# A change to a kernel

A Trainium2 kernel in raw Bass. Each change is traced through the code before it is run; then its result is given, and at the end why.

## The inputs

From the reference program:

~~~python
D_MODEL = 1024
BATCH = 1
SEQ = 256
DEPTH = 1
N_META = 16
S5_WIDTH = D_MODEL // 2
S5_GROUP = 16
S5_GROUPS = S5_WIDTH // S5_GROUP
S5_STATE = 64
DT_MIN = 1e-3
DT_MAX = 1e-1
M_HEADS = 4
M_DK = D_MODEL // 8
M_DV = D_MODEL // 4
M_QK_WIDTH = M_HEADS * M_DK
M_V_WIDTH = M_HEADS * M_DV
M_CHUNK = 64
CONV_WIDTH = 4
D_FF = 4 * D_MODEL
ALPHA = (2.0 * DEPTH) ** 0.25
BETA = (8.0 * DEPTH) ** -0.25
LN_EPS = 1e-5
IN_SIZES = (S5_WIDTH, M_QK_WIDTH, M_QK_WIDTH, M_V_WIDTH, M_V_WIDTH, M_HEADS, M_HEADS, D_MODEL, D_MODEL)
IN_WIDTH = sum(IN_SIZES)
F_GATE_OFFSET = S5_WIDTH + 2 * M_QK_WIDTH + 2 * M_V_WIDTH + M_HEADS
MIX_WIDTH = D_MODEL
MOBA_HEAD_DIM = 64
MOBA_WIDTH = MIX_WIDTH // 2
MOBA_HEADS = MOBA_WIDTH // MOBA_HEAD_DIM
MOBA_BLOCK = 256
MOBA_TOPK = 3
MOBA_Q_CHUNK = 64
GDN_HEAD_DIM = 128
GDN_WIDTH = MIX_WIDTH - MOBA_WIDTH
GDN_HEADS = GDN_WIDTH // GDN_HEAD_DIM
GDN_CONV = 4
GDN_CHUNK = 64
N_GROUPS = 4
EXPERTS_PER_GROUP = 8
EXPERT_TOPK = 2
RMS_EPS = 1e-6
def setup_inputs(seed=0):
    out = dict(first_inputs(seed))
    for name, value in second_inputs(seed + 1).items():
        if name != "x":
            out[name + "_2"] = value
    return out
def setup_inputs(seed=0):
    import zlib
    import numpy as np
    out = dict(_drawn_inputs(seed))
    spreads = {}
    factors = {'qk_conv_b': 4.526,
     's5_lambda_re': 8.0,
     's5_lambda_im': 5.262,
     's5_b_re': 3.906,
     's5_b_im': 4.082,
     's5_c_re': 3.799,
     's5_c_im': 3.537,
     'm_norm_g': 2.924,
     'final_norm_2': 2.859}
    for name, (base, spread) in spreads.items():
        noise = np.random.default_rng([zlib.crc32(name.encode()), seed]).standard_normal(out[name].shape)
        drawn = base * np.exp(spread * noise) if base else spread * noise
        out[name] = __import__('jax').numpy.asarray(drawn.astype(out[name].dtype))
    for name, factor in factors.items():
        out[name] = (out[name] * factor).astype(out[name].dtype)
    return out
~~~

## The kernel

This version passes the check below. Parts that the changes do not touch are left out, as marked.

~~~python
from contextlib import ExitStack
import math
import concourse.bass as bass
from concourse import mybir
FP32 = mybir.dt.float32
FP32R = mybir.dt.float32r
I32 = mybir.dt.int32
ALU = mybir.AluOpType
ACT = mybir.ActivationFunctionType
AX = mybir.AxisListType
P = 128
D = 1024
KT = D // P
SEQ = 256
META = 16
LEN = META + SEQ
TT = SEQ // P
CHUNK = 16
NCH = LEN // CHUNK
S5W, GRP, STATE = 512, 16, 64
NST = (S5W // GRP) * STATE // P
UT = S5W // P
HEADS, DK, DV = 4, 128, 256
# ... lines 24 to 27 left out
NE, EG, NG, EF = 32, 8, 4, 256
SLOTS = 4
# ... lines 30 to 39 left out
def stream_plan():
    plan = [("u", 0, 1)]
    plan += [("qk", i, 1) for i in range(2)]
    plan += [("v", i, 1) for i in range(2)]
    plan += [("o", i, 1) for i in range(2)]
    plan += [("g", i, 1) for i in range(3)]
    plan += [("glu", i, 2) for i in range(2)]
    plan += [("g", 3, 1)]
    plan += [("mout", i, 1) for i in range(2)]
    plan += [("wo", i, 1) for i in range(2)]
# ... lines 50 to 56 stand in the diff
    return plan
STREAM = stream_plan()
CHUNK_AT = {(n, i): at for at, (n, i, _) in enumerate(STREAM)}
def loaded_count(at):
    return 16 * sum(d for k, (_, _, d) in enumerate(STREAM[:at + 1]) if k % SLOTS == at % SLOTS)
def bank_plan():
    order = [("prow", 0), ("prow", 1)] + [("xT", t) for t in range(KT)] + [("lam", 0)]
    order += [("u", t) for t in range(UT)] + [("bT", 0), ("bT", 1), ("cT", 0), ("cT", 1)]
    order += [("bu", k) for k in range(2 * NST)]
    order += [("qk", t) for t in range(8)] + [("i", 0), ("f", 0)]
    order += [("v", k) for k in range(6)] + [("o", k) for k in range(4)]
    order += [("g", t) for t in range(8)]
    order += [("y", t) for t in range(UT)] + [("g", t) for t in range(8, 12)] + [("z", t) for t in range(KT)] + [("gm", 0)]
    for h in range(HEADS):
        order += [("ms", h), ("s", h)]
    order += [("h", k) for k in range(2 * HEADS)] + [("g", t) for t in range(12, 16)]
    order += [("oT", t) for t in range(KT)]
    order += [("ym", t) for t in range(KT)] + [("wo", k) for k in range(4)] + [("h1T", t) for t in range(KT)]
    first = plan_from(order, {})
    uses = {}
    for bank, _ in first.values():
        uses[bank] = uses.get(bank, 0) + 1
# ... lines 79 to 89 stand in the diff
    order += [("wout", k) for k in range(4)] + [("x3T", t) for t in range(KT)] + [("rt", 0), ("rt", 1), ("cum", 0), ("comb", 0)] + [("sT", b) for b in range(4)]
    second = plan_from(order, uses)
    return {**first, **second}
def plan_from(order, uses):
    uses, plan = dict(uses), {}
    for k, name in enumerate(order):
        bank = k % 8
        plan[name] = (bank, uses.get(bank, 0))
        uses[bank] = uses.get(bank, 0) + 1
    return plan
BANK = bank_plan()
def build(nc, a):
    ctx = ExitStack()
    with ctx:
# ... lines 104 to 109 left out
        S = Sems()
        ring = sb("weight_ring", [P, SLOTS, 4096])
        tokA = sb("tokA", [P, TT, D])
        tokB = sb("tokB", [P, TT, D])
        with nc.sbuf_tensor("split", [P, 15360], FP32R) as split:
            pass
        hT = sb("hT", [P, KT, LEN])
# ... lines 117 to 121 left out
        XR = sb("state_region", [P, 2 * NST * LEN])
# ... lines 123 to 126 left out
        ident = sb("ident", [P, P])
# ... lines 128 to 153 left out
        X = XR[:].rearrange("p (c i s n) -> p c i s n", c=2, i=NST, s=CHUNK)
# ... lines 155 to 176 left out
        bcL = XR[:, 4608:4608 + 2 * D].rearrange("p (c n) -> p c n", c=2)
# ... lines 178 to 190 left out
        def bank(*name):
            return ps[BANK[name][0]]
        def slot(name, i, cols):
            return ring[:, CHUNK_AT[name, i] % SLOTS, :].rearrange("p (k n) -> p k n", n=cols)
# ... lines 195 to 200 left out
        gz = vR[:, 1024:2048].rearrange("p (t n) -> p t n", t=TT)
# ... lines 202 to 205 left out
        Tm = convR[:, 0:1024].rearrange("p (q n) -> p q n", q=8)
        Tt = convR[:, 1024:2048].rearrange("p (q n) -> p q n", q=8)
# ... lines 208 to 236 left out
        mv = col(6)
# ... lines 238 to 247 left out
        comb = col(2 * NE)
# ... lines 249 to 254 left out
        def full(*name):
            return S[f"bank{BANK[name][0]}_full"], 1
        def filled(*name):
            return S[f"bank{BANK[name][0]}_full"], BANK[name][1] + 1
        def read(*name):
            return S[f"bank{BANK[name][0]}_read"], 1
        def drained(*name):
            return S[f"bank{BANK[name][0]}_read"], BANK[name][1] + 1
        @block.sync
        def _(sp):
            def w_rows(w, k0, nk, c0, nc_):
                return w[k0 * P:(k0 + nk) * P, c0:c0 + nc_].rearrange("(k p) n -> p k n", p=P)
            w_in, w2 = a["w_in"][0], a["w_in_2"][0]
            def dram(name, i):
# ... lines 269 to 289 left out
                if name == "gz":
                    return [w_rows(w2, 0, KT, C2_GZ, 512)]
                if name == "mv":
# ... lines 293 to 295 left out
            def chunk_used(at):
# ... lines 297 to 302 left out
                    return filled({"glu": "z", "mout": "ym"}.get(name, name), 4 * i + 3)
                if name == "v":
# ... lines 305 to 311 stand in the diff
                    sp.wait_ge(*chunk_used(at - SLOTS))
                srcs = dram(name, i)
                size = 4096 // len(srcs)
                for k, src in enumerate(srcs):
                    dst = ring[:, at % SLOTS, k * size:(k + 1) * size].rearrange("p (k n) -> p k n", n=512)
                    sp.dma_start(dst, src).then_inc(S[f"slot{at % SLOTS}_loaded"], 16)
# ... lines 318 to 345 left out
            def load_ffn(j, q):
                s = (base + q) % SLOTS
                sp.dma_start(ring[:, s, 0:2048].rearrange("p (k n) -> p k n", n=256),
                             wup[bass.ds(j, 1)].squeeze(0)).then_inc(S[f"slot{s}_loaded"], 16)
                sp.dma_start(ring[:, s, 2048:4096].rearrange("p (k n) -> p k n", n=D),
                             wdn[bass.ds(j, 1)].squeeze(0)).then_inc(S[f"slot{s}_loaded"], 16)
# ... lines 352 to 364 left out
            def load_gate_up(e, q):
                s = (base + 2 * q) % SLOTS
                for c, w in enumerate((wg, wu)):
                    sp.dma_start(ring[:, s, 2048 * c:2048 * c + 2048].rearrange("p (k n) -> p k n", n=EF),
                                 w[bass.ds(e, 1)].squeeze(0)).then_inc(S[f"slot{s}_loaded"], 16)
            def load_down(e, q):
                s = (base + 2 * q + 1) % SLOTS
                sp.dma_start(ring[:, s, 0:2048].rearrange("p (k n) -> p k n", n=D),
                             wd[bass.ds(e, 1)].squeeze(0)).then_inc(S[f"slot{s}_loaded"], 16)
# ... lines 374 to 393 left out
            for t in range(TT):
                sp.wait_ge(S["out_ready"], t + 1)
                sp.dma_start(a["out"][0, t * P:(t + 1) * P, :], tokB[:, t, :]).then_inc(S["out_written"], 16)
            sp.wait_ge(S["out_written"], 16 * TT)
        @block.tensor
        def _(pe):
            def free(*name):
                b, n = BANK[name]
                if n:
                    pe.wait_ge(S[f"bank{b}_read"], n)
                return ps[b]
            def arrived(name, i):
                at = CHUNK_AT[name, i]
                pe.wait_ge(S[f"slot{at % SLOTS}_loaded"], loaded_count(at))
# ... lines 408 to 411 left out
            def project_tok(o, w, xT, nk, n0, n1):
                for k in range(nk):
                    last = nc.tensor.matmul(o, xT[:, k, n0:n1], w[:, k, :], start=(k == 0), stop=(k == nk - 1))
                return last
            pe.wait_ge(S["const_ready"], 1)
            pe.wait_ge(S["prow_loaded"], PROW_DMAS * 16)
            for c, n in ((0, P), (1, NROW1)):
                o = free("prow", c)
                nc.tensor.transpose(o[:, 0:n], prow[0:n, c, :], ident[0:n, 0:n]).then_inc(*full("prow", c))
# ... lines 421 to 435 left out
            for t in range(UT):
                o = free("u", t)
                project_T(o[:, 0:LEN], slot("u", 0, 512), t * P, hT, KT, 0, LEN).then_inc(*full("u", t))
# ... lines 439 to 460 left out
            for t in range(8):
# ... lines 462 to 464 left out
                project_T(o[:, 0:LEN], slot("qk", t // 4, 512), (t % 4) * P, hT, KT, 0, LEN).then_inc(*full("qk", t))
# ... lines 466 to 473 left out
            for k in range(6):
# ... lines 475 to 478 left out
                project_tok(o[0:n1 - n0, :], slot("v", k // 3, 512), hT, KT, n0, n1).then_inc(*full("v", k))
            for k in range(4):
# ... lines 481 to 484 left out
                project_tok(o[:, :], slot("o", k // 2, 512), hT, KT, n0, n1).then_inc(*full("o", k))
# ... lines 486 to 580 left out
            pe.sem_inc(S["ffn_down"], 1)
# ... lines 582 to 615 left out
            for c, name in enumerate(("ga", "gb")):
                o = free(name, 0)
                for k in range(KT):
                    last = nc.tensor.matmul(o[0:GH, 0:SEQ], wif2[:, k, 4 * c:4 * c + 4], hT[:, k, 0:SEQ],
                                            start=(k == 0), stop=(k == KT - 1))
                last.then_inc(*full(name, 0))
            for t in range(12):
                if t % 4 == 0:
                    arrived("gqkv", t // 4)
                o = free("gqkv", t)
                project_T(o[:, 0:SEQ], slot("gqkv", t // 4, 512), (t % 4) * P, hT, KT, 0, SEQ)\
# ... lines 627 to 629 left out
            for m in range(TT):
                nc.tensor.transpose(o[:, 4 * m:4 * m + 4], rows[:, 3, m * P:(m + 1) * P], ident[0:GH, 0:GH])
                last = nc.tensor.transpose(o[:, 8 + 4 * m:12 + 4 * m], rows[:, 4, m * P:(m + 1) * P], ident[0:GH, 0:GH])
            last.then_inc(*full("Gc", 0))
            for t in range(8):
                if t % 4 == 0:
                    arrived("mqk", t // 4)
                o = free("mqk", t)
                project_T(o[:, 0:SEQ], slot("mqk", t // 4, 512), (t % 4) * P, hT, KT, 0, SEQ)\
                    .then_inc(*full("mqk", t))
            for t in range(4):
                pe.wait_ge(S["gsq_ready"], t + 1)
# ... lines 642 to 652 stand in the diff
                for h in range(GH):
                    last = nc.tensor.transpose(o[:, h * P:(h + 1) * P], gconv[:, 8 + h, m * P:(m + 1) * P], ident[:])
                last.then_inc(*full("vk", m))
# ... lines 656 to 667 left out
            def scores(h):
                b = MD * (h % 2)
                qh, kh = mq[b:b + MD, h // 2, :], mq[b:b + MD, 4 + h // 2, :]
                o = free("sc", h)
                nc.tensor.matmul(o[:, 0:P], qh[:, 0:P], kh[:, 0:P], start=True, stop=True)
                nc.tensor.matmul(o[:, P:P + SEQ], qh[:, P:SEQ], kh, start=True, stop=True).then_inc(*full("sc", h))
            def probs_T(h):
                pe.wait_ge(S["probs_ready"], h + 1)
                o = free("pT", h)
                for c in range(3):
                    last = nc.tensor.transpose(o[:, c * P:(c + 1) * P], pm[:, h % 2, c * P:(c + 1) * P], ident[:])
                last.then_inc(*full("pT", h))
            def attend(h):
                b = MD * (h % 2)
                pe.wait_ge(*drained("pT", h))
                o = free("av", h)
                w = pTs[:, h % 2, :]
                nc.tensor.matmul(o[b:b + MD, 0:SEQ], mval[:, 0, h * MD:(h + 1) * MD], w[:, 0:SEQ], start=True, stop=False)
                nc.tensor.matmul(o[b:b + MD, P:SEQ], mval[:, 1, h * MD:(h + 1) * MD], w[:, SEQ:SEQ + P],
                                 start=False, stop=True).then_inc(*full("av", h))
            def diag(h, m):
# ... lines 689 to 694 stand in the diff
                        pe.wait_ge(S["T_ready"], 2 * lv - 1 + half)
                    else:
                        pe.wait_ge(S["T_init"], 1)
                    o = free("X", lv, half)
                    for q in range(4):
                        h, m = 2 * half + q // 2, q % 2
                        last = nc.tensor.matmul(o[:, q * P:(q + 1) * P], diag(h, m), Tm[:, 4 * half + q, :],
                                                start=True, stop=True)
                    last.then_inc(*full("X", lv, half))
# ... lines 704 to 709 stand in the diff
                    for q in range(4):
                        g = 4 * half + q
                        last = nc.tensor.matmul(o[:, q * P:(q + 1) * P], Tt[:, g, :], Xb[:, g, :], start=True, stop=True)
                    last.then_inc(*full("Z", lv, half))
                    o = free("ZT", lv, half)
                    for q in range(4):
                        g = 4 * half + q
# ... lines 717 to 722 stand in the diff
            attend(MH - 1)
            pe.wait_ge(S["T_ready"], 2 * LEVELS)
            pe.wait_ge(*drained("vk", 1))
            o = free("U1", 0)
            for h in range(GH):
                last = nc.tensor.matmul(o[:, h * P:(h + 1) * P], Tt[:, 2 * h, :], vb[:, 0, h, :], start=True, stop=True)
# ... lines 729 to 736 left out
            for h in range(GH):
                last = nc.tensor.matmul(o[:, h * P:(h + 1) * P], Tt[:, 2 * h + 1, :], vb[:, 1, h, :], start=True, stop=True)
# ... lines 739 to 751 left out
            for b in range(2):
                o = free("obT", b)
                for q in range(4):
                    h, m = 2 * b + q // 2, q % 2
                    last = nc.tensor.transpose(o[:, q * P:(q + 1) * P], ob[:, m, h, :], ident[:])
                last.then_inc(*full("obT", b))
            pe.wait_ge(*drained("obT", 1))
            for k in range(4):
                if k % 2 == 0:
                    arrived("wout", k // 2)
                o = free("wout", k)
                project_tok(o[:, :], slot("wout", k // 2, 512), mix2T, KT, (k % 2) * P, (k % 2 + 1) * P)\
                    .then_inc(*full("wout", k))
            transposed("x3T", 4)
            for m in range(TT):
                o = free("rt", m)
                project_tok(o[:, 0:NG + NE], wr, hT, KT, m * P, (m + 1) * P).then_inc(*full("rt", m))
# ... lines 769 to 777 left out
            o = free("comb", 0)
# ... lines 779 to 782 left out
            last.then_inc(*full("comb", 0))
            for c in range(BLOCKS // 2):
                o = free("sT", c)
                for q in range(4):
                    last = nc.tensor.transpose(o[:, q * P:(q + 1) * P], ptok[:, q % 2, 2 * c + q // 2, :], ident[:])
                last.then_inc(*full("sT", c))
            pe.wait_ge(*drained("sT", BLOCKS // 2 - 1))
            def gather(b):
                for k in range(KT):
                    for m in range(TT):
                        last = nc.tensor.matmul(ps[6 + k // 4][:, (k % 4) * CAP:(k % 4 + 1) * CAP],
                                                tokB[:, m, k * P:(k + 1) * P], ptok[:, m, b, :],
                                                start=(m == 0), stop=(m == TT - 1))
# ... lines 796 to 804 left out
            def hidden_T(it, e):
                pe.wait_ge(S["hidden_ready"], it * EG + (e + 1))
                for k in range(2):
                    last = nc.tensor.transpose(ps[2 + e % 2][:, k * CAP:(k + 1) * CAP], hid[:, e % 2, k * P:(k + 1) * P],
                                               ident[:])
                last.then_inc(S["hidT_full"], 1)
            def down(it, e):
                if e == 0:
                    pe.wait_ge(S["yg_ready"], it + 1)
                pe.wait_ge(S["hidT_split"], it * EG + (e + 1))
                for k in range(2):
                    pe.wait_ge(S["dn_split"], it * (2 * EG) + (2 * e + k + 1))
                    for n in range(2):
                        last = three(ps[4 + n][:], lambda h: hidTs[:, e % 2, h, k * CAP:(k + 1) * CAP],
                                     lambda h: dns2[:, k, h, 512 * n:512 * n + 512],
                                     e == 0 and k == 0, e == EG - 1 and k == 1)
                    last.then_inc(S["dn_used"], 1)
# ... lines 822 to 829 left out
            def block_of_tokens(it, is_last):
                pe.wait_ge(S["xg_split"], it + 1)
                for e in range(EG):
# ... lines 833 to 835 left out
                    if e >= 2:
                        down(it, e - 2)
# ... lines 838 to 840 left out
                        put_back(0)
                    if e == 3:
# ... lines 843 to 852 stand in the diff
            block_of_tokens(turns, True)
            pe.wait_ge(S["yg_ready"], turns + 2)
# ... lines 855 to 860 left out
        def _(act):
            n_act = [0]
            def link(ins):
                n_act[0] += 1
                ins.then_inc(S["act_chain"], 1)
                act.wait_ge(S["act_chain"], n_act[0])
# ... lines 867 to 870 left out
            for t in range(TT):
                act.dma_start(tokA[:, t, :], a["x"][0, t * P:(t + 1) * P, :]).then_inc(S["x_loaded"], 16)
# ... lines 873 to 939 left out
            A(tokB[:], tokB[:], ACT.Sigmoid).then_inc(S["osig_ready"], 1)
            act.wait_ge(S["conv_ready"], 1)
            sig = rawR[:, 0:8 * LEN]
            A(sig, convR[:], ACT.Sigmoid).then_inc(S["silu_ready"], 1)
# ... lines 944 to 948 left out
            for t in range(KT):
# ... lines 950 to 952 left out
                A(zsig[:, t % 2, :], bank("z", t)[:, SEQ:2 * SEQ], ACT.Sigmoid).then_inc(S["zsig_ready"], 1)
# ... lines 954 to 970 left out
            def up_hi(it, q):
                s = (base + q) % SLOTS
                act.wait_ge(S[f"slot{s}_loaded"], it * 32 + (first[q % SLOTS] + 32 * (q // SLOTS)))
# ... lines 974 to 979 left out
            for t in range(KT):
                act.wait_ge(*filled("h1T", t))
                A(hT[:, t, 0:SEQ], bank("h1T", t)[:, 0:SEQ], ACT.Identity, bias=pcol[:, 1, 56 + t:57 + t],
                  scale=pcol[:, 1, 48 + t:49 + t]).then_inc(*read("h1T", t))
                act.wait_ge(*drained("h1T", t))
                A(xs[:, HI, t, :], hT[:, t, 0:SEQ], ACT.Copy).then_inc(S["x_hi"], 1)
# ... lines 986 to 1001 left out
                    relu_and_hi(it, q, True)
            for q in range(SLOTS):
# ... lines 1004 to 1011 stand in the diff
            def normed_T(name, c0):
                for t in range(KT):
                    act.wait_ge(*filled(name, t))
                    A(hT[:, t, 0:SEQ], bank(name, t)[:, 0:SEQ], ACT.Copy, scale=pcol[:, 1, c0 + t:c0 + t + 1])\
# ... lines 1016 to 1021 left out
            A(rows[:, 4, 0:SEQ], bank("gb", 0)[0:GH, 0:SEQ], ACT.Sigmoid).then_inc(*read("gb", 0))
# ... lines 1023 to 1036 left out
            for g in range(3):
                act.wait_ge(S["gpre_ready"], g + 1)
                A(gsig[:, 4 * g:4 * g + 4, :], gconv[:, 4 * g:4 * g + 4, :], ACT.Sigmoid).then_inc(S["gsilu_ready"], 1)
# ... lines 1040 to 1042 left out
            copy_mqk(2, 8)
            for t in range(4):
                act.wait_ge(*filled("nq", t))
# ... lines 1046 to 1054 stand in the diff
                act.wait_ge(S["dlog_ready"], h + 1)
                A(dec[:, h % 2, 0:384], dec[:, h % 2, 0:384], ACT.Exp).then_inc(S["dec_ready"], 1)
            def copy_X(lv, half):
                act.wait_ge(*filled("X", lv, half))
                A(Xb[:, 4 * half:4 * half + 4, :].rearrange("p q n -> p (q n)"), bank("X", lv, half)[:], ACT.Copy)\
                    .then_inc(*read("X", lv, half))
# ... lines 1061 to 1070 left out
            def copy_av(h):
                b = MD * (h % 2)
                act.wait_ge(*filled("av", h))
                A(mix2T[b:b + MD, h // 2, :], bank("av", h)[b:b + MD, 0:SEQ], ACT.Copy).then_inc(*read("av", h))
            for lv in range(LEVELS):
                copy_X(lv, 0)
                copy_X(lv, 1)
                if lv:
# ... lines 1079 to 1084 stand in the diff
            copy_av(MH - 1)
            act.wait_ge(*filled("U1", 0))
            A(U[:, 0, :, :].rearrange("p h n -> p (h n)"), bank("U1", 0)[:], ACT.Copy).then_inc(*read("U1", 0))
# ... lines 1088 to 1107 left out
            def hi_gate_up(it, e, i):
                s = (base + 2 * e) % SLOTS
                if i == 0:
                    act.wait_ge(S[f"slot{s}_loaded"], it * 128 + (first[2 * (e % 2)] + 32 * (e // 2)))
# ... lines 1112 to 1115 left out
            def hi_down(it, e):
                s = (base + 2 * e + 1) % SLOTS
                act.wait_ge(S[f"slot{s}_loaded"], it * 64 + (first[2 * (e % 2) + 1] + 16 * (e // 2)))
                for i in range(2):
                    act.wait_ge(S["dn_used"], it * (2 * EG) + (2 * e + i + 1))
                    A(dns2[:, i, HI, :], ring[:, s, i * D:(i + 1) * D], ACT.Copy).then_inc(S["dn_hi"], 1)
# ... lines 1122 to 1134 left out
            act.sem_inc(S["gu_used"], 4)
            act.sem_inc(S["dn_used"], 2)
# ... lines 1137 to 1141 left out
            def block_of_tokens(it, is_last):
                for e in range(EG):
                    more = not (is_last and e == EG - 1)
                    for i in range(4):
                        if i == 3:
                            act.wait_ge(S["gu_used"], it * (4 * EG) + (4 * e + 8))
                            A(sg[:, e % 2, :], ps[e % 2][:, 0:EF], ACT.Sigmoid).then_inc(S["sg_ready"], 1)
                        if more:
                            hi_gate_up(it, e + 1, i)
                    if e >= 1:
                        hi_hidden(it, e - 1)
# ... lines 1153 to 1161 stand in the diff
            with act.Fori(0, turns) as it:
                block_of_tokens(it, False)
            block_of_tokens(turns, True)
            mean_square(3)
        @block.vector
        def _(dve):
            V = nc.vector
            n_dve = [0]
            def step(ins):
                n_dve[0] += 1
                ins.then_inc(S["dve_chain"], 1)
            def settle():
                dve.wait_ge(S["dve_chain"], n_dve[0])
            def link(ins):
                step(ins)
                settle()
            def stt(out, in0, scalar, in1, op0, op1):
                return V.scalar_tensor_tensor(out=out, in0=in0, scalar=scalar, in1=in1, op0=op0, op1=op1)
            def layer_stats(rows_, k):
# ... lines 1181 to 1183 left out
                settle()
# ... lines 1185 to 1191 left out
                settle()
                link(V.reciprocal(rstd[:, 0:3] if len(rows_) == 3 else rstd[:, 0:2],
                                  std[:, 0:3] if len(rows_) == 3 else std[:, 0:2]))
            link(V.memset(mv, 1.0))
# ... lines 1196 to 1198 left out
            layer_stats([(tokA[:, 0, :], P), (tokA[:, 1, :], P), (meta, META)], 1)
            for m in range(TT):
                step(V.tensor_scalar(tokA[:, m, :], tokA[:, m, :], mv3[:, m, 0:1], rstd[:, m:m + 1],
                                     ALU.subtract, ALU.mult))
            settle()
# ... lines 1204 to 1211 left out
            V.tensor_tensor(zr.rearrange("p (a b) -> p a b", a=2), lre.rearrange("p (a b) -> p a b", a=2),
                            ldt[:].unsqueeze(2).broadcast_to([NST, 2, STATE]), ALU.mult).then_inc(S["zr_ready"], 1)
# ... lines 1214 to 1371 left out
            for h in range(HEADS):
                b = h % 2
                dve.wait_ge(*filled("ms", h))
                M = bank("ms", h)[:, 0:SEQ]
# ... lines 1376 to 1410 left out
            for k in range(2 * HEADS):
                h, m = k // 2, k % 2
                part = hm[:, m, h * DV:(h + 1) * DV]
# ... lines 1414 to 1416 left out
            V.tensor_tensor(hm, hm, tokB[:], ALU.mult).then_inc(S["gated_ready"], 1)
# ... lines 1418 to 1425 left out
            for k in range(4):
                m, n = k % 2, k // 2
                dve.wait_ge(*filled("wo", k))
                part = tokA[:, m, 512 * n:512 * n + 512]
                stt(part, part, ALPHA, bank("wo", k)[:], ALU.mult, ALU.add).then_inc(*read("wo", k))
            for k in range(4):
                dve.wait_ge(*drained("wo", k))
            def normalised(count, k):
# ... lines 1434 to 1443 left out
                settle()
# ... lines 1445 to 1455 left out
            for t in range(KT):
                dve.wait_ge(S["x_hi"], t + 1)
                lo(xs[:, LO, t, :], hT[:, t, 0:SEQ], xs[:, HI, t, :]).then_inc(S["x_split"], 1)
# ... lines 1459 to 1480 left out
            for m in range(TT):
                for n in range(2):
                    part = tokA[:, m, 512 * n:512 * n + 512]
                    step(V.tensor_tensor(part, part, ps[4 + 2 * m + n][:], ALU.add))
            settle()
# ... lines 1486 to 1496 stand in the diff
                for m in range(TT):
                    ins = V.tensor_scalar(tokB[:, m, :], tokA[:, m, :], rstd[:, m:m + 1], None, ALU.mult)
# ... lines 1499 to 1503 left out
            V.tensor_tensor_scan(rows[:, 3, 0:SEQ], rowone[:].broadcast_to([GH, SEQ]), rows[:, 1, 0:SEQ], 0.0, ALU.mult, ALU.add)\
                .then_inc(S["decay_rows_ready"], 1)
            for g in range(3):
                dve.wait_ge(*drained("gqkv", 4 * g + 3))
                for tap in range(4):
# ... lines 1509 to 1515 left out
                    settle()
            dve.wait_ge(*filled("Gc", 0))
            V.tensor_copy(gc, bank("Gc", 0)[:, 0:16]).then_inc(*read("Gc", 0))
            for g in range(3):
                dve.wait_ge(S["gsilu_ready"], g + 1)
                V.tensor_tensor(gconv[:, 4 * g:4 * g + 4, :], gconv[:, 4 * g:4 * g + 4, :], gsig[:, 4 * g:4 * g + 4, :],
                                ALU.mult).then_inc(S["gconv_ready"], 1)
            for q in range(8):
                step(V.tensor_copy(Tm[:, q, :], ident[:]))
                ins = V.tensor_copy(Tt[:, q, :], ident[:])
                ins.then_inc(S["T_init"], 1) if q == 7 else step(ins)
            for t in range(4):
                dve.wait_ge(*drained("nq", t))
                n2 = gsq[:, 2 * t:2 * t + 2, :]
# ... lines 1530 to 1538 stand in the diff
                for h in range(GH):
                    ins = V.tensor_scalar(vb[:, m, h, :], bank("vk", m)[:, h * P:(h + 1) * P],
                                          gc[:, 8 + 4 * m + h:9 + 4 * m + h], None, ALU.mult)
                    if h == GH - 1:
                        ins.then_inc(*read("vk", m))
                    else:
                        step(ins)
            for h in range(GH):
# ... lines 1547 to 1563 left out
                settle()
# ... lines 1565 to 1567 left out
                settle()
                V.tensor_tensor(aT[:, h, SEQ:384], aT[:, h, SEQ:384], stri[:], ALU.mult).then_inc(S["aT_ready"], 1)
            def logits(h):
                w, o, nm = pm[:, h % 2, :], bank("sc", h), nmax[:, 2 * (h % 2):2 * (h % 2) + 2]
                if h >= 2:
                    dve.wait_ge(*filled("pT", h - 2))
                dve.wait_ge(*filled("sc", h))
                step(stt(w[:, 0:P], o[:, 0:P], MD ** -0.5, negm[:], ALU.mult, ALU.add))
                step(V.tensor_scalar(w[:, P:SEQ], o[:, P:SEQ], MD ** -0.5, None, ALU.mult))
                stt(w[:, SEQ:384], o[:, SEQ:384], MD ** -0.5, negm[:], ALU.mult, ALU.add).then_inc(*read("sc", h))
                settle()
                dve.wait_ge(*drained("sc", h))
                step(V.tensor_reduce(nm[:, 0:1], w[:, 0:P], AX.X, ALU.max, negate=True))
                settle()
                V.tensor_reduce(nm[:, 1:2], w[:, P:384], AX.X, ALU.max, negate=True).then_inc(S["logits_ready"], 1)
            def probs(h):
# ... lines 1584 to 1586 left out
                step(V.tensor_scalar(w[:, 0:P], w[:, 0:P], prec[:, c:c + 1], None, ALU.mult))
                settle()
                V.tensor_scalar(w[:, P:384], w[:, P:384], prec[:, c + 1:c + 2], None, ALU.mult)\
# ... lines 1590 to 1595 stand in the diff
                    for name, M in (("Z", Tm), ("ZT", Tt)):
                        part = M[:, 4 * half:4 * half + 4, :]
                        dve.wait_ge(*filled(name, lv, half))
# ... lines 1599 to 1603 left out
                    step(V.tensor_tensor(Tm[:, 4 * half:4 * half + 4, :], Tm[:, 4 * half:4 * half + 4, :],
                                         Zm[:, 0:4, :], ALU.subtract))
                    settle()
                    V.tensor_tensor(Tt[:, 4 * half:4 * half + 4, :], Tt[:, 4 * half:4 * half + 4, :],
# ... lines 1608 to 1616 left out
            for m in range(TT):
# ... lines 1618 to 1621 left out
                ins = V.tensor_reduce(ss[:, 4 * m:4 * m + 4], Zm[:, 0:4, :], AX.X, ALU.add)
# ... lines 1623 to 1625 left out
            for m in range(TT):
                link(V.tensor_tensor(ob[:, m, :, :], ob[:, m, :, :],
                                     rstd[:, 4 * m:4 * m + 4].unsqueeze(2).broadcast_to([P, GH, GD]), ALU.mult))
                ins = V.tensor_tensor(ob[:, m, :, :].rearrange("p h n -> p (h n)"),
                                      ob[:, m, :, :].rearrange("p h n -> p (h n)"), gz[:, m, :], ALU.mult)
                ins.then_inc(S["ob_ready"], 1) if m else step(ins)
            for k in range(4):
                m, n = k % 2, k // 2
                dve.wait_ge(*filled("wout", k))
                part = tokA[:, m, 512 * n:512 * n + 512]
                V.tensor_tensor(part, part, bank("wout", k)[:], ALU.add).then_inc(*read("wout", k))
# ... lines 1637 to 1639 left out
            dve.sem_inc(S["res_ready"], 1)
            rms(4, 7)
            for m in range(TT):
# ... lines 1643 to 1656 left out
                V.tensor_reduce(ngmax, groups, AX.X, ALU.max, negate=True).then_inc(S["gmax_ready"], 1)
# ... lines 1658 to 1681 left out
            V.tensor_reduce(count[:, 0:1], o[:, 2 * NG:3 * NG], AX.X, ALU.max).then_inc(*read("cum", 0))
# ... lines 1683 to 1695 left out
            dve.wait_ge(*filled("comb", 0))
            V.tensor_copy(wslot, bank("comb", 0)[:, 0:BLOCKS * EG]).then_inc(*read("comb", 0))
            dve.wait_ge(*drained("comb", 0))
            def add_back(m, at):
                dve.wait_ge(S["put_back"], at + (m + 1))
                for n in range(2):
                    part = tokA[:, m, 512 * n:512 * n + 512]
# ... lines 1703 to 1705 left out
            dve.sem_inc(S["added_back"], 1)
# ... lines 1707 to 1712 left out
            def lo_down(it, e):
                for i in range(2):
                    dve.wait_ge(S["dn_hi"], it * (2 * EG) + (2 * e + i + 1))
                    lo(dns2[:, i, LO, :], ring[:, (base + 2 * e + 1) % SLOTS, i * D:(i + 1) * D], dns2[:, i, HI, :])\
                        .then_inc(S["dn_split"], 1)
# ... lines 1718 to 1728 left out
            def block_of_tokens(it, is_last):
                for e in range(EG):
# ... lines 1731 to 1746 left out
                        add_back(1, it * 2)
                    if e != 1:
                        lo_down(it, max(e - 1, 0))
# ... lines 1750 to 1758 stand in the diff
            for m in range(TT):
                add_back(m, turns * 2 + 2)
            dve.wait_ge(S["added_back"], turns * 2 + 5)
            dve.sem_inc(S["res_ready"], 1)
            rms(0, 8)
            settle()
            dve.wait_ge(S["bc_rows_loaded"], 112)
            for m in range(TT):
                V.tensor_tensor(tokB[:, m, :], tokB[:, m, :], bcL[:, 0, :], ALU.mult).then_inc(S["out_ready"], 1)
        @block.gpsimd
        def _(pool):
            G = nc.gpsimd
            n_pool = [0]
            def link(ins):
                n_pool[0] += 1
                ins.then_inc(S["pool_chain"], 1)
                pool.wait_ge(S["pool_chain"], n_pool[0])
            b_in = a["b_in"][0]
            link(G.memset(ident[:], 0.0))
            G.affine_select(out=ident[:], in_=ident[:], compare_op=ALU.not_equal, fill=1.0, base=0,
# ... lines 1779 to 1823 left out
            for m in range(TT):
                link(G.tensor_tensor(tokA[:, m, :], tokA[:, m, :], bc0[:, 0, :], ALU.mult))
                link(G.tensor_tensor(tokA[:, m, :], tokA[:, m, :], bc0[:, 1, :], ALU.add))
            pool.sem_inc(S["h0_ready"], 1)
# ... lines 1828 to 1840 left out
            pool.sem_inc(S["masks_ready"], 1)
            pool.wait_ge(S["bcvo_loaded"], 16)
            for k in range(6):
# ... lines 1844 to 1846 left out
                part = vaug[0:n, k % 3, 2 * c:2 * c + 2, 0:DV]
                G.tensor_tensor(part, part, bcvo[0:n, 0, 512 * c:512 * c + 512].rearrange("p (h n) -> p h n", h=2),
                                ALU.add).then_inc(S["v_biased"], 1)
            for k in range(4):
                c = k // 2
                pool.wait_ge(*drained("o", k))
                part = tokB[:, k % 2, 512 * c:512 * c + 512]
                G.tensor_tensor(part, part, bcvo[:, 1, 512 * c:512 * c + 512], ALU.add).then_inc(S["o_biased"], 1)
            pool.wait_ge(S["gated_ready"], 1)
            G.memset(zeros, 0.0).then_inc(S["zeros_ready"], 1)
            for c, v in enumerate((a["ln1_g"][0], a["ln1_b"][0])):
                pool.dma_start(bcL[:, c, :], v.partition_broadcast(P)).then_inc(S["bc_rows_loaded"], 16)
            pool.wait_ge(S["bc_rows_loaded"], 64)
            pool.wait_ge(S["xn_ready"], 2)
            for m in range(TT):
                link(G.tensor_tensor(tokA[:, m, :], tokB[:, m, :], bcL[:, 0, :], ALU.mult))
                link(G.tensor_tensor(tokA[:, m, :], tokA[:, m, :], bcL[:, 1, :], ALU.add))
                link(G.tensor_scalar(tokA[:, m, :], tokA[:, m, :], ALPHA, None, ALU.mult))
            pool.sem_inc(S["h1_ready"], 1)
            for c, v in enumerate((a["ln2_g"][0], a["ln2_b"][0])):
                pool.dma_start(bcL[:, c, :], v.partition_broadcast(P)).then_inc(S["bc_rows_loaded"], 16)
            pool.wait_ge(S["xn_ready"], 3)
            G.memset(graw[:, :, 0:3], 0.0).then_inc(S["pads_ready"], 1)
            pool.wait_ge(S["xn_ready"], 4)
            G.iota(iota, pattern=[[1, CAP]], base=0, channel_multiplier=0, allow_small_or_imprecise_dtypes=True)\
                .then_inc(S["iota_ready"], 1)
            G.memset(yg, 0.0).then_inc(S["yg_ready"], 1)
            G.memset(pcur, 0.0).then_inc(S["pcur_ready"], 1)
            pool.dma_start(bcL[:, 0, :], a["final_norm_2"].partition_broadcast(P)).then_inc(S["bc_rows_loaded"], 16)
# ... lines 1876 to 1894 left out
~~~

## The check

Each version is built for the chip and then run in the instruction-level simulator with its race detector on. The run must end, and the outputs must be finite and agree with the reference within bounds. A version can fail by a data race, a semaphore race, a deadlock, NaN or inf, wrong values, a read of memory that it has not written, or a refusal by the build. The simulator fills memory that was never written with NaN and refuses most reads of bytes that still belong to an earlier tile.

## Change 1, to the kernel above

~~~diff
--- before.py
+++ after.py
@@ -50,7 +50,7 @@
     plan += [("ffn", i, 2) for i in range(FF // 256)]
     plan += [("gqkv", i, 1) for i in range(3)]
     plan += [("mqk", i, 1) for i in range(2)]
-    plan += [("gz", 0, 1), ("mv", 0, 1)]
+    plan += [("mv", 0, 1), ("gz", 0, 1)]
     plan += [("wout", i, 1) for i in range(2)]
     for e in range(NE):
         plan += [("gu", e, 2), ("dn", e, 1)]
@@ -79,11 +79,11 @@
     order = [("x2T", t) for t in range(KT)] + [("ga", 0), ("gb", 0)] + [("gqkv", t) for t in range(12)]
     order += [("Gc", 0)] + [("mqk", t) for t in range(8)]
     order += [("nq", t) for t in range(4)]
-    order += [("gz", t) for t in range(2)] + [("mv", t) for t in range(2)] + [("vk", t) for t in range(2)]
+    order += [("mv", t) for t in range(2)] + [("vk", t) for t in range(2)]
     for h in range(GH):
         order += [("gb_", h), ("kk", h), ("qk_", h)]
     for lv in range(LEVELS):
-        order += [("X", lv, 0), ("X", lv, 1), ("sc", lv)] + ([("av", lv - 1)] if lv else [])
+        order += [("X", lv, 0), ("X", lv, 1), ("sc", lv)] + ([("av", lv - 1)] if lv else []) + ([("gz", lv)] if lv < 4 else [])
         order += [("Z", lv, 0), ("ZT", lv, 0), ("Z", lv, 1), ("ZT", lv, 1), ("pT", lv)]
     order += [("sc", MH - 1), ("av", MH - 2), ("pT", MH - 1), ("av", MH - 1)]
     order += [("U1", 0), ("AU", 0), ("U2", 0), ("O", 0), ("O", 1)] + [("obT", 0), ("obT", 1)]
@@ -305,7 +305,7 @@
                     return filled("v", 3 * i + 2)
                 if name in ("o", "wo", "wout"):
                     return filled(name, 2 * i + 1)
-                return filled(name, 1)
+                return filled(name, 3 if name == "gz" else 1)
             def load(name, i):
                 at = CHUNK_AT[name, i]
                 if at >= SLOTS:
@@ -642,11 +642,10 @@
                 o = free("nq", t)
                 nc.tensor.matmul(o[:, :], ones[:], gsq[:, 2 * t:2 * t + 2, :].rearrange("p t n -> p (t n)"),
                                  start=True, stop=True).then_inc(*full("nq", t))
-            for name, dst in (("gz", 0), ("mv", 0)):
-                arrived(name, 0)
-                for m in range(TT):
-                    o = free(name, m)
-                    project_tok(o[:, :], slot(name, 0, 512), hT, KT, m * P, (m + 1) * P).then_inc(*full(name, m))
+            arrived("mv", 0)
+            for m in range(TT):
+                o = free("mv", m)
+                project_tok(o[:, :], slot("mv", 0, 512), hT, KT, m * P, (m + 1) * P).then_inc(*full("mv", m))
             pe.wait_ge(S["gconv_ready"], 3)
             for m in range(TT):
                 o = free("vk", m)
@@ -689,6 +688,13 @@
                 return aT[:, h, 0:P] if m == 0 else aT[:, h, SEQ:SEQ + P]
             pe.wait_ge(S["aT_ready"], GH)
             pe.wait_ge(*drained("mv", 1))
+            def output_gate(o, r, k0, k1):
+                for k in range(k0, k1):
+                    last = nc.tensor.matmul(o[:, 0:256], hT[:, k, (r // 2) * P:(r // 2 + 1) * P],
+                                            slot("gz", 0, 512)[:, k, 256 * (r % 2):256 * (r % 2) + 256],
+                                            start=(k == 0), stop=(k == KT - 1))
+                return last
+            arrived("gz", 0)
             for lv in range(LEVELS):
                 for half in range(2):
                     if lv:
@@ -704,6 +710,9 @@
                 scores(lv)
                 if lv:
                     attend(lv - 1)
+                if lv < 4:
+                    o = free("gz", lv)
+                    output_gate(o, lv, 0, 4)
                 for half in range(2):
                     pe.wait_ge(*drained("X", lv, half))
                     o = free("Z", lv, half)
@@ -717,6 +726,8 @@
                         last = nc.tensor.matmul(o[:, q * P:(q + 1) * P], Xb[:, g, :], Tt[:, g, :], start=True, stop=True)
                     last.then_inc(*full("ZT", lv, half))
                 probs_T(lv)
+                if lv < 4:
+                    output_gate(bank("gz", lv), lv, 4, KT).then_inc(*full("gz", lv))
             scores(MH - 1)
             attend(MH - 2)
             probs_T(MH - 1)
@@ -787,6 +798,7 @@
                     last = nc.tensor.transpose(o[:, q * P:(q + 1) * P], ptok[:, q % 2, 2 * c + q // 2, :], ident[:])
                 last.then_inc(*full("sT", c))
             pe.wait_ge(*drained("sT", BLOCKS // 2 - 1))
+            pe.wait_ge(*drained("comb", 0))
             def gather(b):
                 for k in range(KT):
                     for m in range(TT):
@@ -843,10 +855,10 @@
                         pe.wait_ge(S["added_back"], it * 2 + 2)
                         put_back(1)
                 hidden_T(it, EG - 1)
-                down(it, EG - 2)
                 if not is_last:
                     pe.wait_ge(S["added_back"], it * 2 + 3)
                     gather(it + 1)
+                down(it, EG - 2)
                 down(it, EG - 1)
             with pe.Fori(0, turns) as it:
                 block_of_tokens(it, False)
@@ -1004,8 +1016,11 @@
                 relu_and_hi(turns - 1, q, q < SLOTS - 1)
             root(std[:, 0:2], mv3[:, 0:2, 1], eps5, 1.0, 4)
             def mean_square(k):
-                act.wait_ge(S["res_ready"], k)
+                if k > 1:
+                    act.wait_ge(S["res_ready"], k)
                 for m in range(TT):
+                    if k == 1:
+                        act.wait_ge(S["row_tile_ready"], m + 1)
                     A(tokB[:, m, :], tokA[:, m, :], ACT.Square, accum_out=ss[:, m:m + 1]).then_inc(S["act_sq"], 1)
                 act.wait_ge(S["act_sq"], TT * k)
                 A(std[:, 0:TT], ss[:, 0:TT], ACT.Sqrt, bias=eps6, scale=1.0 / D).then_inc(S["std_ready"], 1)
@@ -1046,9 +1061,6 @@
                 A(gsq[:, 2 * t:2 * t + 2, :].rearrange("p t n -> p (t n)"), bank("nq", t)[:], ACT.Sqrt, bias=eps6)\
                     .then_inc(*read("nq", t))
             for m in range(TT):
-                act.wait_ge(*filled("gz", m))
-                A(gz[:, m, :], bank("gz", m)[:], ACT.Sigmoid).then_inc(S["gzsig_ready"], 1)
-            for m in range(TT):
                 act.wait_ge(*filled("mv", m))
                 A(mval[:, m, :], bank("mv", m)[:], ACT.Copy).then_inc(*read("mv", m))
             for h in range(GH):
@@ -1079,6 +1091,10 @@
                     copy_av(lv - 1)
                 softmax(lv)
                 copy_pT(lv)
+                if lv < 4:
+                    act.wait_ge(*filled("gz", lv))
+                    A(gz[:, lv // 2, 256 * (lv % 2):256 * (lv % 2) + 256], bank("gz", lv)[:, 0:256], ACT.Sigmoid)\
+                        .then_inc(S["gzsig_ready"], 1)
             softmax(MH - 1)
             copy_av(MH - 2)
             copy_pT(MH - 1)
@@ -1153,9 +1169,9 @@
                     if e != 1:
                         hi_down(it, max(e - 1, 0))
                 hi_hidden(it, EG - 1)
-                hi_down(it, EG - 1)
                 if not is_last:
                     copy_gathered(it + 1)
+                hi_down(it, EG - 1)
                 act.wait_ge(S["dn_used"], it * (2 * EG) + (2 * EG + 2))
                 A(yg[:, 0:512], ps[4][:], ACT.Copy)
                 A(yg[:, 512:D], ps[5][:], ACT.Copy).then_inc(S["yg_ready"], 1)
@@ -1486,11 +1502,10 @@
             normalised(0, 4)
             dve.wait_ge(S["bc_rows_loaded"], 96)
             for m in range(TT):
-                step(V.tensor_tensor(tokA[:, m, :], tokB[:, m, :], bcL[:, 0, :], ALU.mult))
-            settle()
-            for m in range(TT):
-                ins = V.tensor_tensor(tokA[:, m, :], tokA[:, m, :], bcL[:, 1, :], ALU.add)
-                ins.then_inc(S["res_ready"], 1) if m else step(ins)
+                link(V.tensor_tensor(tokA[:, m, :], tokB[:, m, :], bcL[:, 0, :], ALU.mult))
+                V.tensor_tensor(tokA[:, m, :], tokA[:, m, :], bcL[:, 1, :], ALU.add).then_inc(S["row_tile_ready"], 1)
+            dve.wait_ge(S["row_tile_ready"], TT)
+            dve.sem_inc(S["res_ready"], 1)
             def rms(count, k):
                 dve.wait_ge(S["std_ready"], k)
                 link(V.reciprocal(rstd[:, 0:2], std[:, 0:2]))
@@ -1520,19 +1535,12 @@
                 dve.wait_ge(S["gsilu_ready"], g + 1)
                 V.tensor_tensor(gconv[:, 4 * g:4 * g + 4, :], gconv[:, 4 * g:4 * g + 4, :], gsig[:, 4 * g:4 * g + 4, :],
                                 ALU.mult).then_inc(S["gconv_ready"], 1)
-            for q in range(8):
-                step(V.tensor_copy(Tm[:, q, :], ident[:]))
-                ins = V.tensor_copy(Tt[:, q, :], ident[:])
-                ins.then_inc(S["T_init"], 1) if q == 7 else step(ins)
             for t in range(4):
                 dve.wait_ge(*drained("nq", t))
                 n2 = gsq[:, 2 * t:2 * t + 2, :]
                 link(V.reciprocal(n2, n2))
                 stt(gconv[:, 2 * t:2 * t + 2, :], gconv[:, 2 * t:2 * t + 2, :], GD ** -0.5 if t < 2 else 1.0, n2,
                     ALU.mult, ALU.mult).then_inc(S["gnorm_ready"], 1)
-            for m in range(TT):
-                dve.wait_ge(S["gzsig_ready"], m + 1)
-                V.tensor_tensor(gz[:, m, :], gz[:, m, :], bank("gz", m)[:], ALU.mult).then_inc(*read("gz", m))
             dve.wait_ge(*drained("Gc", 0))
             for m in range(TT):
                 dve.wait_ge(*filled("vk", m))
@@ -1590,6 +1598,10 @@
                     .then_inc(S["probs_ready"], 1)
             dve.wait_ge(S["masks_ready"], 1)
             for lv in range(LEVELS):
+                if 1 <= lv < 5:
+                    dve.wait_ge(S["gzsig_ready"], lv)
+                    part = gz[:, (lv - 1) // 2, 256 * ((lv - 1) % 2):256 * ((lv - 1) % 2) + 256]
+                    V.tensor_tensor(part, part, bank("gz", lv - 1)[:, 0:256], ALU.mult).then_inc(*read("gz", lv - 1))
                 logits(lv)
                 for half in range(2):
                     m4 = lvl[:, lv, :].unsqueeze(1).broadcast_to([P, 4, P])
@@ -1750,9 +1762,9 @@
                 V.tensor_copy(pcur, pslot[:, bass.ds(it, 1), :].rearrange("p b n -> p (b n)"))\
                     .then_inc(S["pcur_ready"], 1)
                 lo_hidden(it, EG - 1)
-                lo_down(it, EG - 1)
                 if not is_last:
                     lo_gathered(it + 1)
+                lo_down(it, EG - 1)
             with dve.Fori(0, turns) as it:
                 block_of_tokens(it, False)
             block_of_tokens(turns, True)
@@ -1867,6 +1879,8 @@
                 pool.dma_start(bcL[:, c, :], v.partition_broadcast(P)).then_inc(S["bc_rows_loaded"], 16)
             pool.wait_ge(S["xn_ready"], 3)
             G.memset(graw[:, :, 0:3], 0.0).then_inc(S["pads_ready"], 1)
+            link(G.tensor_copy(Tm, ident[:].unsqueeze(1).broadcast_to([P, 8, P])))
+            G.tensor_copy(Tt, ident[:].unsqueeze(1).broadcast_to([P, 8, P])).then_inc(S["T_init"], 1)
             pool.wait_ge(S["xn_ready"], 4)
             G.iota(iota, pattern=[[1, CAP]], base=0, channel_multiplier=0, allow_small_or_imprecise_dtypes=True)\
                 .then_inc(S["iota_ready"], 1)
~~~

### Trace

1. The hunks in order.
- Stream: `mv` and `gz` swap ring slots.
- Bank plan: `("gz", lv)` for lv 0 to 3 enters the level loop; later bank indices shift.
- `chunk_used`: `gz` is freed at `filled("gz", 3)`.
- PE: the old `gz` projection goes; `output_gate`, `arrived("gz", 0)`, two half groups per level; a wait on `drained("comb", 0)`; `gather` moves before `down(it, EG - 2)`.
- ACT: `mean_square(1)` waits on `row_tile_ready`; the `gz` sigmoid moves into the level loop; `copy_gathered` moves before `hi_down(it, EG - 1)`.
- DVE: per-tile `row_tile_ready`; the `gz` multiply moves into the level loop; `lo_gathered` moves before `lo_down`. The diff shows the `Tm`/`Tt` copy loop without marks in the new text's neighbour hunk; it is removed from DVE (lines marked `-`).
- Pool: two `tensor_copy` of broadcast `ident` into `Tm`, `Tt`, the second raising `T_init`.

2. Banks. `plan_from` gives bank = position mod 8. Before the level loop: 8 + 2 + 12 + 1 + 8 + 4 + 2 + 2 = 39, plus 3·GH = 12 (GH = 4 from `GDN_HEADS`), so level 0 starts at 51.
- lv 0: X00 3, X01 4, sc0 5, gz0 6, Z00 7, ZT00 0, Z01 1, ZT01 2, pT0 3.
- lv 1 (starts at 60): X 4, 5, sc1 6, av0 7, gz1 0, Z 1, ZT 2, Z 3, ZT 4, pT1 5.
- lv 2 (70): X 6, 7, sc2 0, av1 1, gz2 2, then 3, 4, 5, 6, pT2 7.
- lv 3 (80): X 0, 1, sc3 2, av2 3, gz3 4, then 5, 6, 7, 0, pT3 1.
- lv 4 (90): X 2, 3, sc4 4, av3 5.
LEVELS is 7, since `scores(MH - 1)` follows the loop with MH = 8.

3. Does another group land in the open `gz` bank? Between `output_gate(o, lv, 0, 4)` and `output_gate(..., 4, KT)` only five entries follow, at offsets 1 to 5, so none shares the bank. The Trainium skill, "PSUM — Partial Sum Buffer", states that a first matmul clears bits only in its own bank. `start=(k == 0)` falls once; the group stays whole.

4. Can the `gz` bank's release deadlock? The next user of gz lv's bank is `sc(lv+1)` (banks 6, 0, 2, 4). PE `free("sc", lv+1)` needs `read("gz", lv)`. DVE issues that multiply at the top of trip lv+1, before `logits(lv+1)`, after `gzsig_ready >= lv+1`. ACT raises it after `copy_pT(lv)` and `filled("gz", lv)`; PE fills it right after `probs_T(lv)`, before X of lv+1. X of lv+1 waits `T_ready`, raised in DVE trip lv. X11 reuses bank 5 (sc0, read in `logits(0)`); X10 reuses bank 4 (X01, copied earlier). pT0 reuses bank 3 (X00). No cycle forms. ACT's read precedes DVE's through `gzsig_ready`, so the two never overlap on the bank.

5. Bank counts: each `gz` entry gets one `full` and one `read` increment, in plan order on PE. Bank 6: gz0 fills before sc1; bank 0: ZT00, gz1, sc2, each gated by `free`. Counts agree.

6. `gz` coverage: r = 0 to 3 gives rows r // 2, columns 256·(r % 2); ACT writes `gz[:, lv // 2, 256 * (lv % 2): ...]`, the same mapping, all 2×512. The later reader `ob * gz` is on DVE after many `settle()` and waits; the last multiply (trip 4) is followed by `logits(4)` and later DVE work. `gz` is `vR[:, 1024:2048]`; it is now written later; lines 202 to 205 are left out.

7. Ring. Order gqkv0..2, mqk0, mqk1, mv, gz, wout0, wout1. `mv` waits on gqkv1's use, `gz` on gqkv2's, both early. The chunk four after `gz` is `("dn", 0)`, which waits `filled("gz", 3)`, the last matmul reading the slot. The slot of `("gu", 0)` is mv's. The expert loaders use `base`; their first waits are left out. `loaded_count` is computed from the stream, and both chunks count 1 DMA.

8. `row_tile_ready`. ACT's Square of tile m reads `tokA[:, m]` after the add and writes `tokB[:, m]`, which DVE's `link`ed multiply of the same m has finished reading. DVE's m = 1 multiply reads `tokB[:, 1]` while ACT writes `tokB[:, 0]`: disjoint. `res_ready` still rises once, after `row_tile_ready >= 2`, so k = 2, 3 match.

9. Pool's `Tm`/`Tt` writes. They are `convR[:, 0:1024]` and `convR[:, 1024:2048]`. Previously DVE wrote them after the `gsilu_ready` multiplies. Now Pool writes them after `xn_ready >= 3`. Are the earlier contents of `convR` dead then? The first-layer conv, read by `A(sig, convR[:], ACT.Sigmoid)`, is long done, ordered through `gated_ready`. `xn_ready` 3 is raised in `rms(3, 5)`, after the FFN result was added into `tokA`, so FFN-time aliases are also finished. Does anything write `convR[0:2048]` between `xn_ready` 3 and the old position? Candidates are `graw`, `gconv`, `gsig`. `gconv` and `gsig` hold 12×256 = 3072 values; `convR` matches `8 * LEN` = 2176 values, too small for either, and `graw` (12×259) too. Smaller aliases are defined in left-out lines. `ident` was written by Pool and published by `const_ready`. Operands are SBUF only; a broadcast middle dim has step 0 on the input.

10. Waits lost with the DVE block: none inside it, but DVE's own read-modify of `Tm` relied on its `step` chain. Now the order runs Pool `T_init` → PE `wait_ge(S["T_init"], 1)` → X → ACT → Z `filled` → DVE subtract. `Tm` is covered by Pool's `link` before the `Tt` copy. Closed transitively.

11. New `drained("comb", 0)` wait. Entries after lv 3: lv 4 to 6 have 9 each, so 90 + 27 = 117; tail 4 + 7 → 128; wout 4, x3T 8 → 140; rt 140, 141, cum 142 (bank 6), comb 143 (bank 7), sT banks 0 to 3. `gather(0)` writes ps[6], ps[7], so the wait is what guards comb; cum's read precedes comb's copy on DVE and `ptok` follows from it. x3T banks 4 to 3 were read earlier; rt banks 4, 5 are read before `down`.

12. Expert loop reorder. PE: `hidden_T(7)`, wait `added_back >= 2it+3`, `gather`, `down(6)`, `down(7)`. `added_back` reaches 2it+3 after `add_back(1)` early in the trip. ACT: `hi_down(6)` at e = 7 needs `dn_used >= 16it+14`; with the initial 2, `down(5)` gives 2 + 12 = 14. Then `hi_hidden(7)`, `copy_gathered` (needs gather, now earlier), `hi_down(7)` needs 16it+15, from `down(6)`. `down(6)` needs `dn_split` from `lo_down(6)` at DVE e = 7, before `lo_gathered`. `down(7)` needs `lo_down(7)`, after `lo_gathered`, which needs only `copy_gathered`. No cycle. `gather` uses banks 6, 7; `down` uses 4, 5. The bodies of `copy_gathered` and `lo_gathered` are left out; gate/up matmuls reading the gathered buffer precede `gather` on PE, and the Trainium skill, "TensorE: Matmul & The Clock Gate", states matmuls finish in program order.

13. Weighing. No printed line shows a fault. The riskiest new access is Pool's early write of `Tm`/`Tt` in `convR`, closed by `pool.wait_ge(S["xn_ready"], 3)` before it and `pe.wait_ge(S["T_init"], 1)` after it; next is `gather(0)` on bank 7, closed by `drained("comb", 0)`. The forecast is a pass.

Verdict before the run: it passes the check (chance of passing: 69 in 100).

### Result

The version passed the check.

## Why change 1 passed

A near version failed with a data race:

~~~text
PsumBankConflict: PSUM bank conflict (core 0): PE WRITE(bank7) and the earlier DVE READ(bank7) both use PSUM bank 7, partitions 0-31, and nothing orders them: the earlier instruction is DVE instruction #975 and engine PE is only synchronized with DVE instructions through #974.
Prior Instruction I-6773 : DVE TensorCopy wait:S[bank7_full]>=36 out=[dt.float32@state_region_set+3328:[[8704, 128], [1, 64]]] in=[dt.float32@bank7_set:[[512, 128], [1, 64]]]  update:S[bank7_read]++1
[cut]
~~~

From that version to this one:

~~~diff
--- before.py
+++ after.py
@@ -799,4 +799,5 @@
                 last.then_inc(*full("sT", c))
             pe.wait_ge(*drained("sT", BLOCKS // 2 - 1))
+            pe.wait_ge(*drained("comb", 0))
             def gather(b):
                 for k in range(KT):
@@ -1535,8 +1536,4 @@
                 V.tensor_tensor(gconv[:, 4 * g:4 * g + 4, :], gconv[:, 4 * g:4 * g + 4, :], gsig[:, 4 * g:4 * g + 4, :],
                                 ALU.mult).then_inc(S["gconv_ready"], 1)
-            for q in range(8):
-                step(V.tensor_copy(Tm[:, q, :], ident[:]))
-                ins = V.tensor_copy(Tt[:, q, :], ident[:])
-                ins.then_inc(S["T_init"], 1) if q == 7 else step(ins)
             for t in range(4):
                 dve.wait_ge(*drained("nq", t))
@@ -1883,4 +1880,6 @@
             pool.wait_ge(S["xn_ready"], 3)
             G.memset(graw[:, :, 0:3], 0.0).then_inc(S["pads_ready"], 1)
+            link(G.tensor_copy(Tm, ident[:].unsqueeze(1).broadcast_to([P, 8, P])))
+            G.tensor_copy(Tt, ident[:].unsqueeze(1).broadcast_to([P, 8, P])).then_inc(S["T_init"], 1)
             pool.wait_ge(S["xn_ready"], 4)
             G.iota(iota, pattern=[[1, CAP]], base=0, channel_multiplier=0, allow_small_or_imprecise_dtypes=True)\
~~~

The weakest point is `gather(0)`. It writes `ps[6 + k // 4]` by fixed index, without `free`, so no bank-plan wait guards it. The change removes two `gz` entries from `order` and adds four, which moves every entry after the last of them by two banks. With `LEVELS` = 7, `("comb", 0)` moves from position 141 (bank 5) to 143 (bank 7). Before the change `sT` 0 and 1 held banks 6 and 7, and `drained("sT", BLOCKS // 2 - 1)` was the printed wait ahead of `gather`; the reads of the `sT` banks are in left-out lines. Now the last planned user of bank 7 is DVE's `V.tensor_copy(wslot, bank("comb", 0)[:, 0:BLOCKS * EG])`, and the added `pe.wait_ge(*drained("comb", 0))` puts `gather` after it.

The near version lacks that wait. Its message names a DVE TensorCopy behind `S[bank7_full]>=36` that reads 64 columns of bank 7 and raises `bank7_read`, which fits the `wslot` copy. PE was synchronized only through #974, and the copy is #975. The PE instruction is not printed; it is likely a `gather` matmul into `ps[7]`.

The rule comes from the Trainium skill, "PSUM — Partial Sum Buffer": two engines must not access one bank and quadrant at the same time, or a collision error and wrong data follow. The simulator pass settles nothing about the chip.

The trace in hindsight. Step 11 decided it: it recounted `comb` to position 143, bank 7, noted that `gather(0)` writes `ps[6]` and `ps[7]`, and named `drained("comb", 0)` as the guard, which the near version's message bears out. One remark in step 1 is false: the diff shows the `Tm`/`Tt` copy loop only on lines marked `-`, and it stands unmarked only in the kernel listing. Step 13 ranked that access second, behind Pool's `Tm`/`Tt` writes, though it is the one a run shows breaking. Steps 6, 7, 9 and 12 rested on left-out lines: the aliases of `vR` and `convR`, the expert loaders' first waits, and the bodies of `copy_gathered` and `lo_gathered`. Step 11's claim that `ptok` follows the `cum` read also rested on unprinted lines. The pass settles these doubts for the simulator only.

To carry over. When a change adds or removes entries in a round-robin PSUM bank plan, recount which planned entries last use the banks that later code writes by fixed index, as `gather` does with `ps[6]` and `ps[7]`. Then check that the writing engine waits for each of those reads.
